# A change to a kernel

A Trainium2 kernel in Tile. Each change is traced through the code before it is run; then its result is given, and at the end why.

## The inputs

From the reference program:

~~~python
D_MODEL = 1024
BATCH = 1
SEQ = 2048
DEPTH = 1
GRID_W = 64
ATTN_HEADS = 8
HEAD_DIM = 64
ATTN_WIDTH = ATTN_HEADS * HEAD_DIM
WIN_ROWS = 8
WIN_COLS = 16
Q_COLS = 16
BAND_COLS = 2 * WIN_COLS
CONV_WIDTH = D_MODEL - ATTN_WIDTH
CONV_K = 31
IN_WIDTH = 3 * ATTN_WIDTH + 2 * CONV_WIDTH
N_EXPERTS = 16
EC_CAPACITY_FACTOR = 2
EXPERT_FF = 2048
NORM_EPS = 1e-6
kernel_name = "hybrid_natten_conformer_ec_moe_encoder"
_drawn_inputs = setup_inputs
def setup_inputs(seed: int = 0) -> dict:
    key = jax.random.key(seed)
    ks = jax.random.split(key, 20)
    f32 = jnp.float32
    nrm = lambda k, shape, scale: jax.random.normal(k, shape, f32) * scale
    gain = lambda k, shape: 1.0 + 0.02 * jax.random.normal(k, shape, f32)
    return {
        "x": jax.random.normal(ks[0], (BATCH, SEQ, D_MODEL), f32),
        "norm1_g": gain(ks[1], (DEPTH, D_MODEL)),
        "w_in": nrm(ks[2], (DEPTH, D_MODEL, IN_WIDTH), D_MODEL ** -0.5),
        "rpb": nrm(ks[3], (DEPTH, ATTN_HEADS, 2 * WIN_ROWS - 1, 2 * WIN_COLS - 1), 0.02),
        "conv_w": nrm(ks[4], (DEPTH, CONV_K, CONV_WIDTH), CONV_K ** -0.5),
        "conv_b": nrm(ks[5], (DEPTH, CONV_WIDTH), 0.02),
        "conv_ln_g": gain(ks[6], (DEPTH, CONV_WIDTH)),
        "conv_ln_b": nrm(ks[7], (DEPTH, CONV_WIDTH), 0.02),
        "attn_out_g": gain(ks[8], (DEPTH, ATTN_WIDTH)),
        "conv_out_g": gain(ks[9], (DEPTH, CONV_WIDTH)),
        "w_out": nrm(ks[10], (DEPTH, D_MODEL, D_MODEL), (2 * DEPTH * D_MODEL) ** -0.5),
        "norm2_g": gain(ks[11], (DEPTH, D_MODEL)),
        "w_router": nrm(ks[12], (DEPTH, D_MODEL, N_EXPERTS), D_MODEL ** -0.5),
        "w_gate": nrm(ks[13], (DEPTH, N_EXPERTS, D_MODEL, EXPERT_FF), D_MODEL ** -0.5),
        "w_up": nrm(ks[14], (DEPTH, N_EXPERTS, D_MODEL, EXPERT_FF), D_MODEL ** -0.5),
        "w_down": nrm(ks[15], (DEPTH, N_EXPERTS, EXPERT_FF, D_MODEL), (2 * DEPTH * EXPERT_FF) ** -0.5),
        "final_g": gain(ks[16], (D_MODEL,)),
    }
def setup_inputs(seed=0):
    import zlib
    import numpy as np
    out = dict(_drawn_inputs(seed))
    spreads = {}
    factors = {'norm1_g': 2.822,
     'rpb': 5.79,
     'conv_b': 3.305,
     'conv_ln_g': 4.918,
     'conv_ln_b': 5.644,
     'attn_out_g': 5.829,
     'conv_out_g': 5.747,
     'norm2_g': 5.831,
     'final_g': 2.859}
    for name, (base, spread) in spreads.items():
        noise = np.random.default_rng([zlib.crc32(name.encode()), seed]).standard_normal(out[name].shape)
        drawn = base * np.exp(spread * noise) if base else spread * noise
        out[name] = __import__('jax').numpy.asarray(drawn.astype(out[name].dtype))
    for name, factor in factors.items():
        out[name] = (out[name] * factor).astype(out[name].dtype)
    return out
~~~

## The kernel

This version passes the check below. Parts that the changes do not touch are left out, as marked.

~~~python
from contextlib import ExitStack
import concourse.bass as bass
import concourse.tile as tile
from concourse import mybir
from concourse.masks import make_identity
from concourse._compat import with_exitstack
F32 = mybir.dt.float32
F32R = mybir.dt.float32r
BF16 = mybir.dt.bfloat16
I32 = mybir.dt.int32
AF = mybir.ActivationFunctionType
ALU = mybir.AluOpType
AX = mybir.AxisListType
P = 128
T = 2048
D = 1024
H = 8
E = 16
FF = 2048
CAP = 256
EPS = 1e-6
NEG = -1.0e30
# ... lines 23 to 36 stand in the diff
PV_N = 144
C_ONES, C_TRI, C_IOTA, C_BASE, C_AUX = 0, 128, 256, 512, 528
C_N = 528 + 32
@with_exitstack
def kernel_body(
    ctx: ExitStack,
    tc: tile.TileContext,
    x: bass.AP,
    xT: bass.AP,
    w_in: bass.AP,
    tb: bass.AP,
    pv: bass.AP,
    rows: bass.AP,
# ... lines 50 to 56 left out
):
    nc = tc.nc
    ctx.enter_context(tc.manual_schedule())
    const = ctx.enter_context(tc.tile_pool(name="const", bufs=1))
    dram = ctx.enter_context(tc.tile_pool(name="dram", bufs=1, space=bass.MemoryType.DRAM))
    psum = ctx.enter_context(tc.tile_pool(name="psum", bufs=8, space=bass.MemoryType.PSUM))
    tiny = ctx.enter_context(tc.tile_pool(name="tiny", bufs=4))
# ... lines 64 to 69 left out
    def slot(shape, dt=F32):
        return big.tile(shape, dt, tag="s", name=uid("s"))
    def e2(shape, dt=F32):
        return sm.tile(shape, dt, tag="e2", name=uid("e"))
    def col(n=1, dt=F32, tag="c"):
        return tiny.tile([P, n], dt, tag=f"{tag}{n}", name=uid("c"))
    def bank(shape, dt=F32):
        return psum.tile(shape, dt, tag="b", name=uid("b"))
    pe = [None]
    def mm(o, l, r, start, stop):
        pe[0] = nc.tensor.matmul(o, l, r, start=start, stop=stop)
    def tr(o, i, idt):
        pe[0] = nc.tensor.transpose(o, i, idt)
    def load(dst, src):
        i = nc.sync.dma_start(dst, src)
        tc.add_manual_dep(
            i.ins, pe[0].ins.name, mybir.DependencyInfo(mybir.DependencyClass.Sync, mybir.DependencyReason.DATA),
            reason="load order",
        )
    def mm3(o, lh, ll, rh, rl, start, stop):
        mm(o, lh, rh, start, False)
        mm(o, lh, rl, False, False)
        mm(o, ll, rh, False, stop)
    def split(hi, lo, src):
        nc.scalar.activation(hi, src, AF.Copy)
        nc.vector.tensor_tensor(lo, src, hi.bitcast(F32), op=ALU.subtract)
    ident = const.tile([P, P], F32, name="ident")
    make_identity(nc, ident)
    pv_sb = const.tile([P, PV_N], F32, tag="pv", name="pv_sb")
# ... lines 99 to 104 stand in the diff
        a = col(k)
        nc.vector.tensor_scalar(a, ss, 1.0 / n, EPS, op0=ALU.mult, op1=ALU.add)
        r = col(k)
        nc.gpsimd.tensor_tensor(out=r, in0=a, in1=nhalf[:, :k], op=ALU.pow)
        return r
    qh_scr = dram.tile([H * 64, T], F32R, name="qh_scr")
# ... lines 111 to 117 stand in the diff
    h2_scr = dram.tile([T, D], F32, name="h2_scr")
    hT = []
    def load_xT(c):
        ts_ = []
        for dh in range(2):
            t = slot([P, 4, 512])
            nc.sync.dma_start(
                t, xT[dh * 512 : (dh + 1) * 512, c * 512 : (c + 1) * 512].rearrange("(a p) t -> p a t", p=P)
            )
            ts_.append(t)
        return ts_
    def load_x(c):
        ts_ = []
        for hf in range(2):
            t = slot([P, 2, D])
            r0 = c * 512 + hf * 256
            nc.sync.dma_start(t, x[r0 : r0 + 256, :].rearrange("(a p) d -> p a d", p=P))
            ts_.append(t)
        return ts_
    def norm_scale(xs):
        ms = col(4, tag="ms")
        for j in range(4):
            t = xs[j // 2][:, j % 2, :]
            nc.scalar.activation(t, t, AF.Square, accum_out=ms[:, j : j + 1])
        return rsqrt_mean(ms, D, 4)
    def spread(r):
        rb = bank([P, 512])
        for j in range(4):
            tr(rb[:, j * P : (j + 1) * P], r[:, j : j + 1].to_broadcast([P, P]), ident)
        return rb
    def norm_apply(c, xt, rb):
        parts = [(slot([P, 4, 512], F32R), slot([P, 4, 512], F32R)) for _ in xt]
        def rest(k):
            dh, bs = k // 2, slice(2 * (k % 2), 2 * (k % 2) + 2)
            hi, lo = parts[dh]
            eng = nc.gpsimd if k == POOL_LO and c else nc.vector
            eng.tensor_tensor(out=lo[:, bs], in0=xt[dh][:, bs], in1=hi[:, bs].bitcast(F32), op=ALU.subtract)
        for k in range(4):
            dh, b = divmod(k, 2)
            v = xt[dh]
            for a in range(2 * b, 2 * b + 2):
                g = pv_sb[:, PV_G1 + dh * 4 + a : PV_G1 + dh * 4 + a + 1]
                nc.vector.scalar_tensor_tensor(v[:, a, :], v[:, a, :], g, rb, op0=ALU.mult, op1=ALU.mult)
            bs = slice(2 * b, 2 * b + 2)
            nc.scalar.activation(parts[dh][0][:, bs], v[:, bs], AF.Copy)
            if k:
                rest(k - 1)
        rest(3)
        hT.append(parts)
    def load_w(*cols):
        raw = const.tile([P, 8, 256], F32, tag="ab", name=uid("raw"))
        n = 256 // len(cols)
        for s, f0 in enumerate(cols):
# ... lines 171 to 174 left out
    def split_w(raw, s, eng=None):
        w = slot([P, 2, 8, P], F32R)
        v = raw[:, :, s * P : (s + 1) * P]
        nc.scalar.activation(w[:, 0], v, AF.Copy)
        (eng or nc.gpsimd).tensor_tensor(out=w[:, 1], in0=v, in1=w[:, 0].bitcast(F32), op=ALU.subtract)
        return w
    def proj(ps, w, c, permute=False):
        for d in range(8):
# ... lines 183 to 186 left out
            mm3(ps, w[:, 0, d, :], w[:, 1, d, :], rh, rl, d == 0, d == 7)
    fill, later = [], []
    now, credit = [0], [0.0]
    def pump(t):
        now[0] += t
        credit[0] += t
        while fill and credit[0] >= fill[0][0]:
            cost, f = fill.pop(0)
# ... lines 195 to 198 left out
        while later and later[0][0] <= now[0]:
            later.pop(0)[1]()
    def conv_block(i, u):
        a = slot([P, T])
        tap_w = lambda k: pv_sb[:, PV_CW + i * 31 + k : PV_CW + i * 31 + k + 1]
        def first():
            nc.vector.tensor_scalar(
                a, u, tap_w(15), pv_sb[:, PV_CB + i : PV_CB + i + 1], op0=ALU.mult, op1=ALU.add
            )
        def tap(k):
            sh = k - 15
            s, e = max(0, -sh), T - max(0, sh)
            nc.vector.scalar_tensor_tensor(
                a[:, s:e], u[:, s + sh : e + sh], tap_w(k), a[:, s:e], op0=ALU.mult, op1=ALU.add
            )
        def to_tokens(b):
            ps = bank([P, 4, P])
            for j in range(4):
                tr(ps[:, j, :], a[:, (b * 4 + j) * P : (b * 4 + j + 1) * P], ident)
            st = e2([P, 4, P])
            nc.scalar.activation(st, ps, AF.Copy)
            nc.scalar.dma_start(dw_scr[b, :, :, i * P : (i + 1) * P], st)
# ... lines 221 to 223 left out
        return [(1.3, first)] + [(2.3, lambda k=k: tap(k)) for k in range(31) if k != 15] + [(0, finish)]
    def a_or_g(w, c):
        ps = bank([P, 512])
        proj(ps, w, c)
        return ps
    def gate_a(i, u, wa, wg, c, between=None):
        pg = a_or_g(wg, c)
        sg = e2([P, 512])
# ... lines 232 to 235 left out
        nc.vector.tensor_tensor(u[:, c * 512 : (c + 1) * 512], pa, sg, op=ALU.mult)
    def q_part(b, w, c):
        ps = bank([P, 512])
        proj(ps, w, c, permute=True)
        hi, lo = e2([P, 512], F32R), e2([P, 512], F32R)
        nc.scalar.activation(hi, ps, AF.Copy, scale=0.125)
        nc.vector.scalar_tensor_tensor(lo, ps, 0.125, hi.bitcast(F32), op0=ALU.mult, op1=ALU.subtract)
        cs = slice(c * 512, (c + 1) * 512)
        nc.sync.dma_start(qh_scr[b * P : (b + 1) * P, cs].bitcast(F32), hi.bitcast(F32))
        nc.sync.dma_start(ql_scr[b * P : (b + 1) * P, cs].bitcast(F32), lo.bitcast(F32))
    def k_part(b, w, c):
        ps = bank([P, 512])
        proj(ps, w, c)
        hi, lo = e2([P, 512], F32R), e2([P, 512], F32R)
        split(hi, lo, ps)
        cs = slice(c * 512, (c + 1) * 512)
        nc.sync.dma_start(kh_scr[b * P : (b + 1) * P, cs].bitcast(F32), hi.bitcast(F32))
        nc.sync.dma_start(kl_scr[b * P : (b + 1) * P, cs].bitcast(F32), lo.bitcast(F32))
    def v_part(hh, wh, wl, t):
        c, j = divmod(t, 4)
        ps = bank([P, 256])
        for d in range(8):
# ... lines 258 to 271 stand in the diff
        for scr, o in ((qh_scr, (h % 2) * 64), (ql_scr, (1 - h % 2) * 64)):
# ... lines 273 to 279 stand in the diff
            load(kl.bitcast(F32), kl_scr[h * 64 : (h + 2) * 64, :].bitcast(F32))
# ... lines 281 to 296 stand in the diff
        kind, i = jobs[n]
        if kind == "a":
            raws[n] = load_w(2048 + i * P, 1536 + i * P)
        elif kind == "v":
            raws[n] = load_w(1024 + i * 256)
        elif i % 2 == 0:
            raws[n] = raws[n + 1] = load_w(512 * (kind == "k") + i * P)
    def prepare(n):
        kind, i = jobs[n]
        raw = raws.pop(n)
        if kind == "v":
            wh, wl = slot([P, 8, 256], F32R), slot([P, 8, 256], F32R)
            nc.scalar.activation(wh, raw, AF.Copy)
            nc.gpsimd.tensor_tensor(out=wl, in0=raw, in1=wh.bitcast(F32), op=ALU.subtract)
            ws[n] = (wh, wl)
# ... lines 312 to 327 left out
    u = slot([P, T])
# ... lines 329 to 341 left out
    for n, (kind, i) in enumerate(jobs):
        if n + 1 < len(jobs):
            fetch(n + 1)
        w = ws.pop(n)
        if kind == "a":
            u = slot([P, T])
        for c in range(4):
            if c == 2 and n + 1 < len(jobs):
                prepare(n + 1)
            if kind == "a":
                gate_a(i, u, w[1], w[0], c)
                pump(9.4)
            elif kind == "v":
                if i == 1 and c == 3:
                    break
                for t in range(4):
                    v_part(i, *w, c * 4 + t)
                    pump(2.5)
                if i == 1:
                    if c == 0:
# ... lines 362 to 375 stand in the diff
        ymv[c] = col(8, tag="mv")
        load(ys[c], dw_scr[c])
    def conv_stats(c, t):
        bst = col(6, tag="bs")
        nc.vector.bn_stats(bst, ys[c][:, t])
        nc.vector.bn_aggr(ymv[c][:, 2 * t : 2 * t + 2], bst)
    def conv_rstd(c):
        ymv[c, "r"] = rsqrt_mean(ymv[c].rearrange("p (r k) -> p r k", k=2)[:, :, 1], 1.0, 4)
    def conv_norm(c, t):
        y = ys[c][:, t]
        nc.vector.tensor_scalar(
            y, y, ymv[c][:, 2 * t : 2 * t + 1], ymv[c, "r"][:, t : t + 1], op0=ALU.subtract, op1=ALU.mult
        )
        nc.gpsimd.tensor_tensor(out=y, in0=y, in1=ln_gb[:, 0], op=ALU.mult)
        nc.gpsimd.tensor_tensor(out=y, in0=y, in1=ln_gb[:, 1], op=ALU.add)
    def conv_store(c):
        nc.gpsimd.dma_start(y_scr[c], ys[c])
    def wo_load(b):
        raw = slot([P, 2, D])
        load(raw, w_out[b * 256 : (b + 1) * 256, :].rearrange("(e p) f -> p e f", p=P))
        wo[b] = [None, None, raw]
    def wo_lead(b, s, k):
        if wo[b][0] is None:
            wo[b][0:2] = slot([P, 2, D], F32R), slot([P, 2, D], F32R)
        hi, lo, raw = (v[:, s, k * 512 : (k + 1) * 512] for v in wo[b])
        nc.gpsimd.tensor_scalar(hi, raw, pv_sb[:, PV_OG + b * 2 + s : PV_OG + b * 2 + s + 1], None, op0=ALU.mult)
    def wo_rest(b, s, k):
# ... lines 403 to 421 stand in the diff
        khv = kh.rearrange("p (r c) -> p r c", c=64)[:, r0 : r0 + nr, c0 : c0 + ncol]
# ... lines 423 to 488 stand in the diff
    def stage_y(t):
        ym[t] = e2([P, 512])
        nc.sync.dma_start(ym[t], y_scr[t // 4, :, t % 4])
    def stage_z(t):
        nc.scalar.activation(ym[t], ym[t], AF.Silu)
        junk = e2([P, 512])
# ... lines 495 to 510 stand in the diff
            m = slot([P, 2, 2, 4, P], F32R)
            mc[t], mc[t + 1] = m[:, 0], m[:, 1]
        m = mc[t]
        ps = bank([P, 4, P])
# ... lines 515 to 531 stand in the diff
            r2s[t] = rsqrt_mean(ss[:, 0:1], D)
    def stage_h(t):
        xt = xm[t]
        nc.sync.dma_start(acc[t * P : (t + 1) * P, :], xt[:, 0])
        nc.vector.scalar_tensor_tensor(xt[:, 1], xt[:, 0], r2s.pop(t), g2, op0=ALU.mult, op1=ALU.mult)
        nc.sync.dma_start(h2_scr[t * P : (t + 1) * P, :], xt[:, 1])
    def stage_d(t):
        xt = xm.pop(t)
        if t % 2 == 0:
            hts[t] = slot([P, 2, 8, P])
            hts[t + 1] = hts[t][:, 1]
            hts[t] = hts[t][:, 0]
        ht = hts[t]
        for b in range(2):
            ps = bank([P, 4, P])
            for j in range(4):
                tr(ps[:, j, :], xt[:, 1, (b * 4 + j) * P : (b * 4 + j + 1) * P], ident)
            if b == 0:
                nc.scalar.activation(ht[:, 0:4], ps, AF.Copy)
            else:
                nc.vector.tensor_copy(ht[:, 4:8], ps)
    def stage_r(t):
        ht = hts.pop(t)
        lg = bank([P, E])
        for d in range(8):
            mm(lg, ht[:, d], wr[:, d, :], d == 0, d == 7)
        mx = col()
        nc.vector.tensor_reduce(mx, lg, axis=AX.X, op=ALU.max)
        ex = col(E, tag="ex")
        nc.vector.tensor_scalar(ex, lg, mx, None, op0=ALU.subtract)
        nc.gpsimd.tensor_tensor(out=ex, in0=euler, in1=ex, op=ALU.pow)
        exs[t] = ex
    def stage_s(t):
        ex = exs.pop(t)
        sx = col()
        nc.vector.tensor_reduce(sx, ex, axis=AX.X, op=ALU.add)
        rx = col()
        nc.vector.reciprocal(rx, sx)
        nc.vector.tensor_scalar(aff[:, t, :], ex, rx, None, op0=ALU.mult)
    row0, rk, wins = [], [], {}
    def stage_k(t):
        if t == 0:
            row0.append(slot([P, 16, P]))
            rk.append(bank([P, 16]))
            mm(rk[0], ones16, zero16, True, False)
        a = aff[:, t, 0:1]
        ps = bank([P, P])
        tr(ps, a.to_broadcast([P, P]), ident)
        row = row0[0][:, t]
        nc.scalar.activation(row, ps, AF.Copy)
        w = []
        for k in range((t + 7) // 8):
            n = min(8, t - 8 * k)
            g = e2([P, 8, P], BF16)
            nc.vector.tensor_scalar(
                g[:, :n], row0[0][:, 8 * k : 8 * k + n], a, None, op0=ALU.is_lt, op1=ALU.add,
                accum_out=cnt[:, t, k : k + 1],
            )
            w += [g[:, j] for j in range(n)]
        eq, g = e2([P, P]), e2([P, P], BF16)
        nc.vector.scalar_tensor_tensor(eq, row, a, tri, op0=ALU.is_equal, op1=ALU.mult)
        nc.vector.scalar_tensor_tensor(g, row, a, eq, op0=ALU.is_lt, op1=ALU.add)
        wins[t] = w + [g]
    def stage_l(t):
# ... lines 596 to 602 stand in the diff
    for c in range(4):
        o = 12 * c
        on(o, lambda c=c: conv_load(c))
        for t in range(4):
            on(o + 7 + t, lambda c=c, t=t: conv_stats(c, t))
            on(o + 12 + t, lambda c=c, t=t: conv_norm(c, t))
        on(o + 10, lambda c=c: conv_rstd(c))
        on(o + 16, lambda c=c: conv_store(c))
    for b in range(4):
        on((58, 66, 90, 106)[b], lambda b=b: wo_load(b))
        for n in range(4):
# ... lines 614 to 655 stand in the diff
    nc.vector.tensor_copy(small[:, 0 : 2 * P], cs_t[:, C_ONES : C_ONES + 2 * P])
    ones16, tri = small[:, 0:P], small[:, P : 2 * P]
    levels = const.tile([P, 15], I32, name="levels")
    nc.vector.tensor_copy(levels, cs_t[:, C_IOTA + 1 : C_IOTA + 16])
    zero16 = small[:, 2 * P : 2 * P + 16]
    nc.vector.memset(zero16, 0.0)
    cnt = const.tile([P, 16, 2], F32, name="cnt")
    nc.vector.memset(cnt, 0.0)
    def gate_parts(ts_, e0, g):
        rest = e2([P, 16, g])[:, ts_]
        av = aff[:, ts_, e0 : e0 + g]
        gv = [aux[:, ts_, e0 : e0 + g, 2 + k] for k in range(3)]
        nc.vector.tensor_copy(gv[0], av)
        nc.vector.tensor_tensor(rest, av, gv[0], op=ALU.subtract)
        nc.vector.tensor_copy(gv[1], rest)
        nc.vector.tensor_tensor(gv[2], rest, gv[1], op=ALU.subtract)
    def route(e0, g, bits):
        thr = const.tile([P, g], I32, name=uid("thr"))
# ... lines 674 to 677 left out
        def offer(b, nb):
# ... lines 679 to 682 left out
            nc.vector.tensor_tensor(
                cand, thr[:, :].unsqueeze(1).to_broadcast([P, k, g]), lv[:, :].unsqueeze(2).to_broadcast([P, k, g]),
                op=ALU.bitwise_or,
            )
            ge = e2([P, k, g, 16], BF16)
            nc.vector.tensor_tensor(
                ge, aff[:, :, e0 : e0 + g].rearrange("p t e -> p e t").unsqueeze(1).to_broadcast([P, k, g, 16]),
                cand.bitcast(F32).unsqueeze(3).to_broadcast([P, k, g, 16]), op=ALU.is_ge,
            )
            red = tiny.tile([P, k, g], BF16, tag=f"red{e0}", name=uid("rd"), bufs=2)
            with nc.allow_low_precision("counts up to 16"):
                nc.vector.tensor_reduce(red, ge, axis=AX.X, op=ALU.add)
            state["red"] = red
        def count(b, nb):
            tot = bank([P, (1 << nb) - 1, g])
            mm(tot, ones16, state["red"], True, True)
            state["tot"] = tot
        def take(b, nb):
# ... lines 701 to 704 left out
            with nc.allow_low_precision("counts up to 15"):
                nc.vector.tensor_reduce(keep, kf.rearrange("p k g -> p g k"), axis=AX.X, op=ALU.add)
# ... lines 707 to 709 left out
        while b:
            nb = min(bits, b)
            b -= nb
            def step(b=b, nb=nb, prev=prev):
                if prev is None:
# ... lines 715 to 721 left out
        def choose():
            take(*prev)
            sel = e2([P, 2, 17, g], BF16)
            state["sel"] = sel
            for k, op in ((0, ALU.is_gt), (1, ALU.is_equal)):
                nc.vector.tensor_tensor(
                    sel[:, k, 0:16], av, thr.bitcast(F32).unsqueeze(1).to_broadcast([P, 16, g]), op=op,
                )
            nc.vector.memset(sel[:, :, 16], 0.0)
        def before():
            sel = state["sel"]
            pre = bank([P, 2, 17, g])
            mm(pre, tri, sel, True, False)
            for t in range(16):
                mm(
                    pre[:, :, t + 1 : 17], ones16, sel[:, :, t].unsqueeze(2).to_broadcast([P, 2, 16 - t, g]),
# ... lines 738 to 740 left out
        def place():
# ... lines 742 to 744 left out
            pg, pe_, ke = e2([P, 16, g]), e2([P, 16, g]), e2([P, 16, g])
            nc.vector.scalar_tensor_tensor(pg, pre[:, 0, 0:16], -BIG, sel[:, 0, 0:16], op0=ALU.add, op1=ALU.mult)
            nc.vector.tensor_tensor(pe_, pre[:, 1, 0:16], ngt[:, :].unsqueeze(1).to_broadcast([P, 16, g]), op=ALU.add)
            nc.vector.scalar_tensor_tensor(ke, pe_, float(CAP), sel[:, 1, 0:16], op0=ALU.is_lt, op1=ALU.mult)
            nc.vector.scalar_tensor_tensor(pe_, pe_, -BIG, ke, op0=ALU.add, op1=ALU.mult)
            nc.vector.scalar_tensor_tensor(slots[:, :, e0 : e0 + g], pg, BIG, pe_, op0=ALU.add, op1=ALU.add)
            gate_parts(slice(0, 16), e0, g)
        return steps + [(choose, before), (place, lambda: None)]
    ids, gates, hot = {}, {}, {}
    def one_hot(e, ts_):
        if e not in hot:
            hot[e] = slot([P, 16, 256], BF16)
        for t in ts_:
            nc.vector.tensor_scalar(hot[e][:, t], iota, slots[:, t, e : e + 1], None, op0=ALU.is_equal)
    def make_list(e):
        oh = hot.pop(e)
        lp = bank([P, 2, 8])
        for hf in range(2):
            for t in range(16):
                mm(lp[:, hf, 0:5], oh[:, t, hf * P : (hf + 1) * P], aux[:, t, e, :], t == 0, t == 15)
        ls = col(12, tag="ls")
        l3 = ls.rearrange("p (h k) -> p h k", h=2)
        nc.vector.tensor_copy(l3[:, :, 0:5], lp[:, :, 0:5])
        idx = [col(1, I32, tag="idx") for _ in range(2)]
        for hf in range(2):
            nc.vector.scalar_tensor_tensor(
                idx[hf], l3[:, hf, 0:1], float(P), l3[:, hf, 1:2], op0=ALU.mult, op1=ALU.add
            )
        gt = col(2, tag="gt")
        nc.vector.tensor_tensor(gt, l3[:, :, 3], l3[:, :, 4], op=ALU.add)
        nc.vector.tensor_tensor(gt, gt, l3[:, :, 2], op=ALU.add)
        ids[e], gates[e] = idx, gt
    xs_raw, xsT = {}, {}
    def gather_rows(dst, src, idx):
        for hf in range(2):
            nc.gpsimd.indirect_dma_start(
                out=dst[:, hf, :], out_offset=None, in_=src,
                in_offset=bass.IndirectOffsetOnAxis(ap=idx[hf][:, :1], axis=0),
            )
    def gather(e):
        xs_raw[e] = slot([P, 2, D])
        gather_rows(xs_raw[e], h2_scr[:, :], ids[e])
    def turn(e, b):
        if b == 0:
            xsT[e] = (slot([P, 8, 256], F32R), slot([P, 8, 256], F32R))
        hi, lo = xsT[e]
        ps = bank([P, 2, 256])
        for hf in range(2):
            for j in range(2):
                d = b * 2 + j
                tr(ps[:, j, hf * P : (hf + 1) * P], xs_raw[e][:, hf, d * P : (d + 1) * P], ident)
        split(hi[:, b * 2 : b * 2 + 2], lo[:, b * 2 : b * 2 + 2], ps)
    raw_w, hl_w = {}, {}
    def load_part(u, part):
        e, k = divmod(u, 8)
        fs = slice(k * 256, (k + 1) * 256)
        if part < 2:
            raw = slot([P, 8, 256])
            load(raw, (w_gate, w_up)[part][e][:, fs].rearrange("(d p) f -> p d f", p=P))
        else:
            raw = slot([P, 2, D])
            load(raw, w_down[e][fs, :].rearrange("(c p) m -> p c m", p=P))
        raw_w[u, part] = raw
    def split_part(u, part, k):
        if k == 0:
            shape = [P, 8, 256] if part < 2 else [P, 2, D]
            hl_w[u, part] = (slot(shape, F32R), slot(shape, F32R))
        split(*(v.rearrange("p a b -> p (a b)")[:, k * 1024 : (k + 1) * 1024] for v in (*hl_w[u, part], raw_w[u, part])))
        if k == 1 and 0 < u < NU - 2:
            load_part(u + 2, part)
    hid = {}
    accs = {}
    def up_chunk(e, j):
        u = e * 8 + j // 2
        xh, xl = xsT[e]
        fs = slice((j % 2) * P, (j % 2 + 1) * P)
        ps = bank([P, 2, 256])
        for i in range(2):
            wh, wl = hl_w[u, i]
            for d in range(8):
                mm3(ps[:, i], wh[:, d, fs], wl[:, d, fs], xh[:, d], xl[:, d], d == 0, d == 7)
        return ps
    def act_chunk(e, j, ps):
        s = e2([P, 256])
        nc.scalar.activation(s, ps[:, 0], AF.Silu)
        nc.vector.tensor_tensor(s, s, ps[:, 1], op=ALU.mult)
        h = e2([P, 2, 256], F32R)
        split(h[:, 0], h[:, 1], s)
        hid[e, j] = h
    def down_chunk(e, j):
        if j == 0:
            accs[e] = [bank([P, 512]) for _ in range(4)]
        h = hid.pop((e, j))
        wh, wl = hl_w[e * 8 + j // 2, 2]
        for m in range(2):
            ms = slice(m * P, (m + 1) * P)
            for n in range(2):
                ns = slice(n * 512, (n + 1) * 512)
                mm3(
                    accs[e][m * 2 + n], h[:, 0, ms], h[:, 1, ms], wh[:, j % 2, ns], wl[:, j % 2, ns],
                    j == 0, j == 15,
                )
    def finish_expert(e):
        eo = slot([P, 2, D])
        for m in range(2):
            for n in range(2):
                dst = eo[:, m, n * 512 : (n + 1) * 512]
                g = gates[e][:, m : m + 1]
                if n == 0:
                    nc.scalar.activation(dst, accs[e][m * 2 + n], AF.Copy, scale=g)
                else:
                    nc.vector.tensor_scalar(dst, accs[e][m * 2 + n], g, None, op0=ALU.mult)
            nc.gpsimd.indirect_dma_start(
                out=acc[:, :], out_offset=bass.IndirectOffsetOnAxis(ap=ids[e][m][:, :1], axis=0),
                in_=eo[:, m, :], in_offset=None, compute_op=ALU.add,
# ... lines 860 to 866 stand in the diff
        if t + 3 < 16:
# ... lines 868 to 894 stand in the diff
            stage_k(t - 2)
        stage_c(t, 1)
        if t >= 1:
            stage_r(t - 1)
        if t >= 2:
            stage_l(t - 2)
        if t >= 11:
            load_part(*((0, 0), (0, 1), (0, 2), (1, 0), (1, 1))[t - 11])
    base = e2([P, 48])
    nc.sync.dma_start(base, cst[:, C_BASE : C_BASE + 48])
    load_part(1, 2)
    stage_h(15)
    tables = const.tile([P, 4 * D], BF16, tag="ab", name="tables")
    iota = tables[:, 0:256]
    aux = tables[:, 256 : 256 + 16 * E * 5].rearrange("p (t e k) -> p t e k", t=16, e=E)
    slots = tables[:, 256 + 16 * E * 5 : 256 + 16 * E * 7].bitcast(F32).rearrange("p (t e) -> p t e", e=E)
# ... lines 911 to 913 left out
    nc.vector.tensor_copy(
        aux[:, :, :, 0:2], base[:, 16:48].rearrange("p (t k) -> p t k", k=2).unsqueeze(2).to_broadcast([P, 16, E, 2]),
    )
    stage_k(14)
    gate_parts(slice(0, 15), 0, 1)
# ... lines 919 to 925 left out
    c0 = col(16, tag="ct")
    nc.vector.tensor_tensor(c0, cnt[:, :, 0], cnt[:, :, 1], op=ALU.add)
    nc.vector.tensor_tensor(c0, base[:, 0:16], c0, op=ALU.subtract)
    nc.vector.tensor_tensor(slots[:, :, 0], c0, rk[0], op=ALU.add)
    one_hot(0, range(16))
    gate_parts(slice(15, 16), 0, 1)
# ... lines 932 to 937 left out
    for part in range(3):
        load_part(2, part)
    todo, early = {}, {}
    def at(j, f, when=todo):
        when.setdefault(j, []).append(f)
    def steps_at(j, steps):
        for k, (f, g) in enumerate(steps):
            at(j + k, f)
            at(j + k + 1, g, early)
# ... lines 947 to 949 left out
    def final_load(t):
        y = slot([P, 2, D])
        nc.sync.dma_start(y[:, 0], acc[t * P : (t + 1) * P, :])
        fin[t] = y
    def final_norm(t):
        y = fin[t]
        ss = col(2, tag="ss")
        nc.scalar.activation(y[:, 1], y[:, 0], AF.Square, accum_out=ss[:, 0:1])
        fin[t, "r"] = rsqrt_mean(ss[:, 0:1], D)
    def final_store(t):
        y = fin.pop(t)
        nc.vector.scalar_tensor_tensor(y[:, 1], y[:, 0], fin.pop((t, "r")), last["fg"], op0=ALU.mult, op1=ALU.mult)
        nc.sync.dma_start(out[t * P : (t + 1) * P, :], y[:, 1])
    last = {}
    def last_begin():
        last["fg"] = slot([P, D])
        nc.sync.dma_start(last["fg"], rows[T : T + D].partition_broadcast(P))
        last["mine"] = slot([P, 2, D])
        gather_rows(last["mine"], acc[:, :], ids[E - 1])
    for e in range(1, E):
        j = (e - 1) * 16 + {1: 9, 2: 10}.get(e, 4)
        at(j, lambda e=e: one_hot(e, range(8)))
        at(j + 1, lambda e=e: one_hot(e, range(8, 16)))
        at(j + 2, lambda e=e: make_list(e))
        at(j + 2, lambda e=e: gather(e))
        for b in range(4):
            at(e * 16 - 2 + b // 2, lambda e=e, b=b: turn(e, b))
    at((E - 1) * 16 + 1, last_begin)
    for t in range(16):
        j = (E - 1) * 16 + 2 + t * 3 // 4
        at(j, lambda t=t: final_load(t))
        at(j + 1, lambda t=t: final_norm(t))
        at(j + 2, lambda t=t: final_store(t))
    for jj in range(E * 16 + 1):
        e, j = divmod(jj, 16)
        u = jj // 2
        ps = up_chunk(e, j) if e < E else None
        for f in early.pop(jj, []):
# ... lines 988 to 990 left out
        if jj:
            down_chunk(*divmod(jj - 1, 16))
# ... lines 993 to 996 left out
        for f in todo.pop(jj, []):
# ... lines 998 to 1002 left out
    mine, fg = last["mine"], last["fg"]
    res = slot([P, 2, D])
    for m in range(2):
        ss = col(2, tag="fs")
        for n in range(2):
            ns = slice(n * 512, (n + 1) * 512)
# ... lines 1009 to 1021 left out
def _bias_index():
# ... lines 1023 to 1026 left out
    for cv, ncol in enumerate(CV_COLS):
        cb, c0 = ((0, 0), (1, 8), (3, 40))[cv]
        off = TB_OFF[cv]
        for rv, nr in enumerate(RV_ROWS):
            rg, r0 = ((0, 0), (1, 4), (3, 20))[rv]
            q_r, q_c = (rg * 8 + qr)[:, None, None], (cb * 16 + qc)[:, None, None]
            k_r, k_c = (r0 + np.arange(nr))[None, :, None], (c0 + np.arange(ncol))[None, None, :]
            rs = np.clip(q_r - 4, 0, 24)
            cs = np.clip(q_c - 8, 0, 48)
            ok = (k_r >= rs) & (k_r < rs + 8) & (k_c >= cs) & (k_c < cs + 16)
            at = (k_r - q_r + 7) * 31 + (k_c - q_c + 15)
# ... lines 1038 to 1100 left out
~~~

## The check

Each version is built for the chip and then run in the instruction-level simulator with its race detector on. The run must end, and the outputs must be finite and agree with the reference within bounds. A version can fail by a data race, a semaphore race, a deadlock, NaN or inf, wrong values, a read of memory that it has not written, or a refusal by the build. The simulator fills memory that was never written with NaN and refuses most reads of bytes that still belong to an earlier tile. Tile gives a tile its slot at its first write; tiles of one tag take their slots in the order in which the code first writes them, while other ready work may be reordered; a deadlock over slots is found when the kernel is built. The race detector takes semaphore waits and drains, with what follows from them, as order. Queue order serves between TensorE's matmuls and transposes, except in the row-tile case below; on another engine it does not order a compute instruction's write after an earlier compute instruction's read, whatever the distance. It also counts as data races, when nothing orders them, two engines on one PSUM bank and 32-partition quadrant, reads included; two matmuls from different row tiles of one tiling mode into one bank and quadrant; and two Pool instructions in which different Q7 cores both read or both write the same 16 partitions, the cores being counted from each operand's start partition. A wait on an engine's compute instruction covers its earlier compute instructions. Most reads of SBUF or PSUM bytes last written under another tensor's name are refused, padding included.

## Change 1, to the kernel above

~~~diff
--- before.py
+++ after.py
@@ -23,14 +23,14 @@
 BIG = 1024.0
 EULER = 2.718281828459045
 N_SLOTS = 22
-PT_DVE = 2
-PT_END = 116
+NORM_POOL = 2
 POOL_LO = 1
 LAG = 9
 RG = [(0, 0, 12), (1, 4, 16), (1, 12, 16), (2, 20, 12)]
 RV_ROWS = [12, 16, 12]
 CB = [(0, 0, 24), (1, 8, 32), (1, 24, 32), (2, 40, 24)]
 CV_COLS = [24, 32, 24]
+CBO = [0, 3, 1, 2]
 TB_OFF = [0, 1920, 960]
 TB_W = 3200
 PV_G1, PV_CW, PV_CB, PV_OG = 0, 8, 132, 136
@@ -99,6 +99,8 @@
     nc.sync.dma_start(pv_sb, pv)
     nhalf = const.tile([P, 8], F32, name="nhalf")
     nc.gpsimd.memset(nhalf, -0.5)
+    one = const.tile([P, 1], F32, name="one")
+    nc.gpsimd.memset(one, 1.0)
     euler = const.tile([P, E], F32, name="euler")
     nc.gpsimd.memset(euler, EULER)
     def rsqrt_mean(ss, n, k=1):
@@ -111,7 +113,7 @@
     ql_scr = dram.tile([H * 64, T], F32R, name="ql_scr")
     kh_scr = dram.tile([H * 64, T], F32R, name="kh_scr")
     kl_scr = dram.tile([H * 64, T], F32R, name="kl_scr")
-    v_scr = dram.tile([H, 4, 64, 8, 64], F32, name="v_scr")
+    v_scr = dram.tile([H, 4, 64, 8, P], F32R, name="v_scr")
     dw_scr = dram.tile([4, P, 4, 512], F32, name="dw_scr")
     y_scr = dram.tile([4, P, 4, 512], F32, name="y_scr")
     acc = dram.tile([T, D], F32, name="acc")
@@ -258,14 +260,16 @@
             lh = hT[c][d // 4][0][:, d % 4, j * P : (j + 1) * P]
             ll = hT[c][d // 4][1][:, d % 4, j * P : (j + 1) * P]
             mm3(ps, lh, ll, wh[:, d, :], wl[:, d, :], d == 0, d == 7)
-        st = e2([P, 4, 64])
-        nc.scalar.activation(st, ps.rearrange("p (h d) -> p h d", h=4), AF.Copy)
+        st = e2([P, 4, P], F32R)
+        parts = st.rearrange("p (a b) (k d) -> p a (b k) d", b=2, k=2)
+        split(parts[:, :, 0::3], parts[:, :, 1:3], ps.rearrange("p (a b d) -> p a b d", a=2, b=2))
         r0 = 2 * (t % 2)
         nc.scalar.dma_start(
-            v_scr[hh * 4 : (hh + 1) * 4, r0 : r0 + 2, :, t // 2, :].rearrange("h r c d -> (r c) h d"), st
+            v_scr[hh * 4 : (hh + 1) * 4, r0 : r0 + 2, :, t // 2, :].rearrange("h r c d -> (r c) h d").bitcast(F32),
+            st.bitcast(F32),
         )
     heads = {}
-    tbs = {}
+    tbs, vts = {}, {}
     def load_qk(h):
         qt = slot([P, T], F32R)
         hs = slice(h * 64, (h + 1) * 64)
@@ -273,7 +277,7 @@
             load(qt[o : o + 64].bitcast(F32), scr[hs].bitcast(F32))
         kh = slot([P, T], F32R)
         load(kh.bitcast(F32), kh_scr[hs].bitcast(F32).unsqueeze(0).to_broadcast([2, 64, T]))
-        heads[h] = [qt, kh, None, None]
+        heads[h] = [qt, kh, None]
     def load_kl(h):
         if h % 2 == 0:
             kl = slot([P, T], F32R)
@@ -281,16 +285,17 @@
         else:
             kl = heads[h - 1][2]
         heads[h][2] = kl
-    def load_v(h):
-        vt = slot([P, 32, 64])
-        for cb, (_, c0, ncol) in enumerate(CB):
-            load(vt[: 4 * ncol, cb * 8 : cb * 8 + 8, :], v_scr[h, :, c0 : c0 + ncol])
-        heads[h][3] = vt
-    def load_tb(h):
-        for k, (o, w) in enumerate(((0, TB_OFF[1]), (TB_OFF[1], TB_W - TB_OFF[1]))):
-            t = slot([P, w])
-            load(t, tb[h, :, o : o + w])
-            tbs[h, k] = t
+    def load_v(h, k):
+        vt = slot([P, 2, 8, P], F32R)
+        for j, cb in enumerate(CBO[2 * k : 2 * k + 2]):
+            _, c0, ncol = CB[cb]
+            load(vt[: 4 * ncol, j].bitcast(F32), v_scr[h, :, c0 : c0 + ncol].bitcast(F32))
+            vts[h, cb] = vt[:, j]
+    def load_tb(h, k):
+        o, w = ((0, TB_OFF[1]), (TB_OFF[1], TB_W - TB_OFF[1]))[k]
+        t = slot([P, w])
+        load(t, tb[h, :, o : o + w])
+        tbs[h, k] = t
     jobs = [("q", 1), ("a", 1), ("q", 2), ("q", 3), ("a", 2), ("k", 0), ("k", 1), ("a", 3), ("k", 2), ("k", 3), ("v", 0), ("v", 1)]
     ws, raws = {}, {}
     def fetch(n):
@@ -362,14 +367,15 @@
                         load_qk(0)
                         load_kl(0)
                     elif c == 1:
-                        load_tb(0)
-                        load_v(0)
+                        load_tb(0, 0)
+                        load_tb(0, 1)
+                        load_v(0, 0)
             else:
                 (q_part if kind == "q" else k_part)(i, w[0], c)
                 pump(4.4)
         if kind == "a":
             fill += conv_block(i, u)
-    attn = [slot([P, 4, 512]) for _ in range(4)]
+    attn = [slot([P, T]) for _ in range(4)]
     ys, ymv, wo = {}, {}, {}
     def conv_load(c):
         ys[c] = slot([P, 4, 512])
@@ -403,19 +409,18 @@
         hi, lo, raw = (v[:, s, k * 512 : (k + 1) * 512] for v in wo[b])
         g = pv_sb[:, PV_OG + b * 2 + s : PV_OG + b * 2 + s + 1]
         nc.vector.scalar_tensor_tensor(lo, raw, g, hi.bitcast(F32), op0=ALU.mult, op1=ALU.subtract)
-    tiles = [(h, rg, cb) for h in range(H) for rg in range(4) for cb in range(4)]
-    st_p, st_pt, sums, outs = {}, {}, {}, {}
-    asq, ara = {}, {}
+    tiles = [(h, cb, rg) for h in range(H) for cb in CBO for rg in range(4)]
+    st_p, st_ps, pts, sums, outs = {}, {}, {}, {}, {}
     def scores(i):
-        h, rg, cb = tiles[i]
+        h, cb, rg = tiles[i]
         cv, c0, ncol = CB[cb]
         rv, r0, nr = RG[rg]
-        if cb == 0:
-            sums[h, rg] = (col(4, tag="nm"), col(4, tag="rs"))
+        if rg == 0:
+            sums[h, cb] = (col(4, tag="nm"), col(4, tag="rs"))
         bt = tbs[h, cv % 2]
         boff = TB_OFF[cv] % TB_OFF[1] + sum(RV_ROWS[:rv]) * ncol
         n = nr * ncol
-        qt, kh, kl, vt = heads[h]
+        qt, kh, kl = heads[h]
         off = (h % 2) * 64
         qs = slice((rg * 4 + cb) * P, (rg * 4 + cb + 1) * P)
         ps = bank([P, 512])
@@ -423,66 +428,78 @@
         klv = kl.rearrange("p (r c) -> p r c", c=64)[off : off + 64, r0 : r0 + nr, c0 : c0 + ncol]
         mm(ps[:, :n], qt[:, qs], khv, True, False)
         mm(ps[:, :n], qt[off : off + 64, qs], klv, False, True)
-        nm, rs_ = sums[h, rg]
+        nm, rs_ = sums[h, cb]
         s = e2([P, 512])
         nc.vector.tensor_tensor_reduce(
             out=s[:, :n], in0=ps[:, :n], in1=bt[:, boff : boff + n], scale=-1.0, scalar=3.0e38,
-            op0=ALU.add, op1=ALU.min, accum_out=nm[:, cb : cb + 1],
+            op0=ALU.add, op1=ALU.min, accum_out=nm[:, rg : rg + 1],
         )
         nc.scalar.activation(
-            s[:, :n], s[:, :n], AF.Exp, bias=nm[:, cb : cb + 1], scale=-1.0, accum_out=rs_[:, cb : cb + 1]
+            s[:, :n], s[:, :n], AF.Exp, bias=nm[:, rg : rg + 1], scale=-1.0, accum_out=rs_[:, rg : rg + 1]
         )
         st_p[i] = s
+    def normed(i):
+        h, cb, rg = tiles[i]
+        n = RG[rg][2] * CB[cb][2]
+        s, rs_ = st_p[i], sums[h, cb][1]
+        ri = col(1, tag="ri")
+        nc.vector.reciprocal(ri, rs_[:, rg : rg + 1])
+        eng = nc.gpsimd if i % NORM_POOL else nc.vector
+        eng.tensor_scalar(s[:, :n], s[:, :n], ri, None, op0=ALU.mult)
+    def places(v, rg):
+        if rg == 0:
+            return v[:, 0:5:2].unsqueeze(1)
+        if rg == 3:
+            return v[:, 11:16:2].unsqueeze(1)
+        return v[:, 3 + (rg - 1) * 4 : 9 + (rg - 1) * 4].rearrange("p (a b) q -> p a b q", a=2)[:, :, 0::2]
     def transposes(i):
-        h, rg, cb = tiles[i]
+        h, cb, rg = tiles[i]
         nk = 4 * CB[cb][2]
         nch = RG[rg][2] // 4
         s = st_p.pop(i)
-        ps = bank([P, 512])
+        ps = bank([P, 4, P])
         for c in range(nch):
-            tr(ps[:nk, c * P : (c + 1) * P], s[:, c * nk : (c + 1) * nk], ident)
-        pt = e2([P, 512])
-        if i % 5 < PT_DVE or i >= PT_END:
-            nc.vector.tensor_copy(pt[:nk, : nch * P], ps[:nk, : nch * P])
-        else:
-            nc.scalar.activation(pt[:nk, : nch * P], ps[:nk, : nch * P], AF.Copy)
-        st_pt[i] = pt
+            tr(ps[:nk, c], s[:, c * nk : (c + 1) * nk], ident)
+        if rg == 0:
+            pts[h, cb] = (slot([P, 16, P], F32R), slot([P, 16, P], F32R))
+        hi, lo = (places(v[:nk], rg) for v in pts[h, cb])
+        src = ps[:nk, :nch].rearrange("p (a b) q -> p a b q", b=nch // hi.shape[1])
+        nc.scalar.activation(hi, src, AF.Copy)
+        st_ps[i] = (hi, lo, src)
+    def rests(i):
+        hi, lo, src = st_ps.pop(i)
+        nc.vector.tensor_tensor(lo, src, hi.bitcast(F32), op=ALU.subtract)
     def values(i):
-        h, rg, cb = tiles[i]
+        h, cb, k = tiles[i]
         nk = 4 * CB[cb][2]
-        rc0, nch = RG[rg][1] // 4, RG[rg][2] // 4
-        pt = st_pt.pop(i)
-        vt = heads[h][3]
-        if cb == 0:
-            outs[h, rg] = bank([P, 4, 64])
-        o = outs[h, rg]
-        for c in range(nch):
-            mm(
-                o[:, cb], pt[:nk, c * P : (c + 1) * P], vt[:nk, cb * 8 + rc0 + c, :], c == 0, c == nch - 1,
-            )
-        if cb == 3:
-            ri = col(4, tag="ri")
-            nc.vector.reciprocal(ri, sums[h, rg][1])
-            nc.vector.tensor_tensor(
-                attn[rg][:, :, h * 64 : (h + 1) * 64], o, ri[:, :].unsqueeze(2).to_broadcast([P, 4, 64]), op=ALU.mult
-            )
-    def attn_sumsq(rg, cb):
-        if cb == 0:
-            asq[rg] = col(4, tag="as")
-        junk = e2([P, 512])
-        nc.scalar.activation(junk, attn[rg][:, cb], AF.Square, accum_out=asq[rg][:, cb : cb + 1])
-    def attn_rms(rg):
-        ara[rg] = rsqrt_mean(asq[rg], 512, 4)
-    def attn_scale(rg, cb):
-        eng = nc.gpsimd if rg < 1 else nc.vector
-        eng.tensor_scalar(attn[rg][:, cb], attn[rg][:, cb], ara[rg][:, cb : cb + 1], None, op0=ALU.mult)
+        if k == 0:
+            outs[h, cb] = bank([P, 4, P])
+        o, vt = outs[h, cb], vts[h, cb]
+        for g in ((0, 1, 2), (3, 4), (5, 6), (7,))[k]:
+            r0, nr = ((0, 1), (0, 2), (0, 2), (1, 2), (1, 2), (2, 2), (2, 2), (3, 1))[g]
+            at = 15 if g == 7 else 2 * g
+            for p, part in enumerate(pts[h, cb]):
+                nc_mm = nc.tensor.matmul(
+                    o[:, r0 : r0 + nr], vt[:nk, g], part[:nk, at : at + nr],
+                    start=g == 0 and p == 0, stop=g == 7 and p == 1, skip_group_check=True,
+                )
+                pe[0] = nc_mm
+        if k == 3:
+            del pts[h, cb]
+            a = (h % 2) * 64
+            mine, rest = slice(a, a + 64), slice(64 - a, 128 - a)
+            t = e2([P, 4, P])
+            nc.scalar.activation(t[mine], o[rest], AF.Copy)
+            dst = attn[h // 2][mine].rearrange("p (r b c) -> p r b c", b=4, c=16)[:, :, cb]
+            ov, tv = (v[mine].rearrange("p g (r c) -> p (g r) c", c=16) for v in (outs.pop((h, cb)), t))
+            nc.vector.tensor_tensor(dst, ov, tv, op=ALU.add)
     gains = const.tile([P, 2 * D], F32, tag="ab", name="gains")
     nc.scalar.dma_start(gains, rows[0:2048].partition_broadcast(P))
     ln_gb, g2 = gains[:, 0:D].rearrange("p (a d) -> p a d", a=2), gains[:, D : 2 * D]
     wr = const.tile([P, 8, E], F32, name="wr")
     nc.scalar.dma_start(wr, w_router.rearrange("p (d e) -> p d e", d=8))
     aff = const.tile([P, 16, E], F32, name="aff")
-    ma, mc, ym, yr, xm, hts, r2s, exs = {}, {}, {}, {}, {}, {}, {}, {}
+    ma, mc, ym, yr, xm, hts, r2s, exs, asq, ara = {}, {}, {}, {}, {}, {}, {}, {}, {}, {}
     def stage_x(t):
         xm[t] = slot([P, 2, D])
         nc.sync.dma_start(xm[t][:, 0], x[t * P : (t + 1) * P, :])
@@ -495,16 +512,22 @@
         ss = col(2, tag="ys")
         nc.scalar.activation(junk, ym[t], AF.Square, accum_out=ss[:, 0:1])
         yr[t] = rsqrt_mean(ss[:, 0:1], 512)
-    def stage_w(t):
-        nc.vector.tensor_scalar(ym[t], ym[t], yr.pop(t), None, op0=ALU.mult)
-    def stage_a(rg, cb):
-        if cb == 0:
-            ma[rg] = (slot([P, 4, 512], F32R), slot([P, 4, 512], F32R))
-        ps = bank([P, 4, P])
-        for j in range(4):
-            tr(ps[:, j, :], attn[rg][:, cb, j * P : (j + 1) * P], ident)
-        hi, lo = (v.rearrange("p j (r k c) -> p j r k c", r=8, k=4)[:, :, :, cb] for v in ma[rg])
-        split(hi, lo, ps.rearrange("p j (r c) -> p j r c", r=8))
+    def stage_a(u):
+        ts_ = slice(u * 256, (u + 1) * 256)
+        m = slot([P, 2, 4, 256], F32R)
+        sq = [e2([P, 2, 256]) for _ in range(2)]
+        for b in range(4):
+            nc.scalar.activation(m[:, 0, b], attn[b][:, ts_], AF.Copy)
+            nc.vector.tensor_tensor(m[:, 1, b], attn[b][:, ts_], m[:, 0, b].bitcast(F32), op=ALU.subtract)
+            nc.scalar.activation(sq[b // 2][:, b % 2], attn[b][:, ts_], AF.Square)
+        for t in range(2):
+            ma[2 * u + t] = m[:, :, :, t * P : (t + 1) * P]
+            asq[2 * u + t] = [sq[b // 2][:, b % 2, t * P : (t + 1) * P] for b in range(4)]
+    def stage_q(t):
+        ps = bank([P, 2])
+        for b, q in enumerate(asq.pop(t)):
+            mm(ps[:, 0:1], q, one, b == 0, b == 3)
+        ara[t] = rsqrt_mean(ps[:, 0:1], 512)
     def stage_b(t):
         y = ym.pop(t)
         if t % 2 == 0:
@@ -515,17 +538,19 @@
         for j in range(4):
             tr(ps[:, j, :], y[:, j * P : (j + 1) * P], ident)
         split(m[:, 0], m[:, 1], ps)
-    def stage_c(t, n, halfway=None):
-        mh, ml = ma[t // 4]
-        ts_, ns = slice((t % 4) * P, (t % 4 + 1) * P), slice(n * 512, (n + 1) * 512)
-        ps = bank([P, 512])
-        for e in range(8):
-            if e == 4 and halfway:
-                halfway()
-            wh, wl = wo[e // 2][0:2]
-            lh, ll = (mh[:, e, ts_], ml[:, e, ts_]) if e < 4 else (mc[t][:, 0, e - 4], mc[t][:, 1, e - 4])
-            mm3(ps, lh, ll, wh[:, e % 2, ns], wl[:, e % 2, ns], e == 0, e == 7)
-        nc.vector.tensor_tensor(xm[t][:, 0, ns], ps, xm[t][:, 0, ns], op=ALU.add)
+    def stage_c(t, n, first=0):
+        ns = slice(n * 512, (n + 1) * 512)
+        for part in range(2):
+            ps = bank([P, 512])
+            for e in range(4):
+                wh, wl = wo[(0 if part else 2) + e // 2][0:2]
+                lh, ll = (v[:, k, e] for v in ((ma if part else mc)[t],) for k in range(2))
+                mm3(ps, lh, ll, wh[:, e % 2, ns], wl[:, e % 2, ns], e == 0, e == 3)
+            if part == 0 and n == 0:
+                stage_q(t)
+            nc.vector.scalar_tensor_tensor(
+                xm[t][:, 0, ns], ps, (ara if part else yr)[t], xm[t][:, 0, ns], op0=ALU.mult, op1=ALU.add
+            )
         if n:
             ss = col(2, tag="ss")
             nc.scalar.activation(xm[t][:, 1], xm[t][:, 0], AF.Square, accum_out=ss[:, 0:1])
@@ -596,7 +621,7 @@
         for j, g in enumerate(wins.pop(t)):
             mm(rk[0][:, j : j + 1], g, ones16[:, 0:1], False, j == t == 15)
     NT_ = len(tiles)
-    LS, LT = 4, 2
+    LS, LT = 6, 2
     beside = {}
     def on(i, *fs):
         beside.setdefault(i, []).extend(fs)
@@ -614,42 +639,45 @@
             i = (68, 76, 98, 114)[b] + (2 * n if b < 3 else n)
             on(i, lambda b=b, n=n: wo_lead(b, n // 2, n % 2))
             on(i + 2, lambda b=b, n=n: wo_rest(b, n // 2, n % 2))
-    for cb in range(4):
-        on(116 + cb, lambda cb=cb: attn_sumsq(0, cb))
-        on(120 + cb, lambda cb=cb: attn_scale(0, cb))
-        on(123 + cb, lambda cb=cb: stage_a(0, cb))
-    on(119, lambda: attn_rms(0))
     on(112, lambda: stage_y(0), lambda: stage_y(1))
-    on(114, lambda: stage_x(0))
-    on(116, lambda: stage_x(1))
+    on(119, lambda: stage_x(0))
+    on(121, lambda: stage_x(1))
     on(120, lambda: stage_y(2))
     on(124, lambda: stage_z(0))
     on(125, lambda: stage_z(1))
-    on(126, lambda: stage_w(0))
-    on(127, lambda: stage_w(1))
+    on(127, lambda: stage_b(0))
     for i in range(-LS, NT_):
-        if i < 0:
+        if -4 <= i < 0:
             v_part(1, *w, 16 + i)
             pump(100)
-        if i + LS < NT_:
-            h, rg, cb = tiles[i + LS]
-            k = rg * 4 + cb
+        if 0 <= i + LT < NT_:
+            transposes(i + LT)
+        j = i + LS
+        if j < NT_:
+            h, k = divmod(j, 16)
+            if k == 3:
+                load_v(h, 1)
             if h + 1 < H:
-                if k == 1:
-                    load_tb(h + 1)
                 if k == 3:
                     load_qk(h + 1)
                 if k == 5:
                     load_kl(h + 1)
-                if k == 7:
-                    load_v(h + 1)
-            scores(i + LS)
+                if k == 8:
+                    load_tb(h + 1, 0)
+                if k == 13:
+                    load_v(h + 1, 0)
+            if h and k == 0:
+                load_tb(h, 1)
+            scores(j)
+        if 0 <= j - 1 < NT_:
+            normed(j - 1)
         if 0 <= i + LT < NT_:
-            transposes(i + LT)
+            rests(i + LT)
         if i >= 0:
             values(i)
         for f in beside.pop(i, []):
             f()
+    stage_a(0)
     cs_t = e2([P, 512])
     nc.sync.dma_start(cs_t, cst[:, 0:512])
     small = const.tile([P, 2 * PV_N], BF16, tag="pv", name="small")
@@ -860,7 +888,6 @@
             )
     NU = E * 8
     order = [(p_, k) for p_ in range(3) for k in range(2)]
-    stage_c(0, 0, lambda: stage_b(0))
     for t in range(0, 16):
         if t + 2 < 16:
             stage_x(t + 2)
@@ -868,27 +895,15 @@
             stage_y(t + 3)
         if t + 1 < 16:
             stage_b(t + 1)
-        rg, tt = t // 4 + 1, t % 4
-        if rg < 4:
-            for cb in ((), (0,), (1,), (2, 3))[tt]:
-                stage_a(rg, cb)
-            if tt == 0:
-                for cb in range(4):
-                    attn_sumsq(rg, cb)
-                attn_rms(rg)
+        if t % 2 == 1 and t < 15:
+            stage_a((t + 1) // 2)
         if t >= 1:
             stage_h(t - 1)
         if t + 2 < 16:
             stage_z(t + 2)
         if t >= 2:
             stage_s(t - 2)
-        if t:
-            stage_c(t, 0)
-        if t + 2 < 16:
-            stage_w(t + 2)
-        if rg < 4:
-            for cb in ((0,), (1,), (2, 3), ())[tt]:
-                attn_scale(rg, cb)
+        stage_c(t, 0)
         if t >= 1:
             stage_d(t - 1)
         if t >= 2:
~~~

### Trace

1. Diff walk.
   - Constants: PT_* go, and NORM_POOL, CBO and LS=6 come in. A const tile `one` is added.
   - `v_scr` widens to 128 columns of F32R. `v_part` stores a hi/lo pair per head.
   - `load_v` and `load_tb` take halves. `vts` uses tag "s".
   - `attn` becomes four [P, T] tiles, channels by tokens.
   - Tiles run (h, cb, rg). `normed`, `places` and `rests` are added. `pts` takes two "s" slots per (h, cb). `values` accumulates overlapping columns of one bank.
   - `stage_w` goes. `yr` and the new `ara` (from `stage_q`) are applied inside `stage_c`. `stage_a` works on 256 tokens.
   - In the t loop, `stage_a` runs at odd t and `stage_c(t, 0)` runs for every t.

2. `v_part` layout. "p (a b) (k d) -> p a (b k) d" gives indices b0k0, b0k1, b1k0, b1k1. `0::3` writes b0k0 and b1k1 (hi), and `1:3` writes the lo halves. Even heads are therefore [hi, lo] and odd heads [lo, hi]. In `values`, `a = (h % 2) * 64` puts `mine` on the hi half, and `t[mine]` takes the other half from `o[rest]`. The sum is the full product, with consistent head placement.

3. `places` against `values`.
   - rg 0 writes places 0, 2, 4; rg 1 writes 3, 5, 6, 8; rg 2 writes 7, 9, 10, 12; rg 3 writes 11, 13, 15.
   - `values` reads g0 at 0; g1 at 2,3; g2 at 4,5; g3 at 6,7; g4 at 8,9; g5 at 10,11; g6 at 12,13; g7 at 15. Place 14 is never read, and every other place has a writer.
   - k=0 needs rg 1, which `rests(i + 1)` supplied one trip earlier. k=2 needs rg 3, likewise written by then. No unwritten read appears.

4. Does the overlapping accumulation lose a part? Only g=0, p=0 has `start`, on column group 0. The Trainium skill's PSUM page states that a first matmul clears the bits of the whole bank, and a later one without the flag overwrites where the bit is clear and adds where it is set. g1 over columns 0 and 1 adds on 0 and overwrites 1; g3 then adds on 1 and overwrites 2. M=128 covers all quadrants, so the sums are right.

5. Operands of the new instructions. `normed` on Pool touches SBUF only. `rests` and the final add each take one PSUM input. The `stage_q` matmul contracts the squares with `one`, which was memset; `ps[:, 0:1]` is written over 4 matmuls and only that column is read. The bias halves match: cb 0 and 3 have cv 0 and 2, giving half 0; cb 1 and 2 give half 1. All closed.

6. "s" slots in the attention loop (N_SLOTS = 22; the pool line itself is left out). At i=110: wo 6 plus one raw, attn 4, qt/kh/kl 3, tb 2, v 3, pts 4 = 23. The 23rd is `lo`, first written by DVE in `rests(112)`. `values(111)` frees two pts and needs only `rests(111)`, issued at i=109. TensorE reaches it through `transposes(113)` and `scores(117)`, whose inputs are already made. With engines advancing separately this resolves, so it is pressure rather than a cycle.

7. The tiny pool: `tiny` has `bufs=4`, and `col()` with n=1 and the default tag names tag "c1". Its users include both tiles, `a` and `r`, of `rsqrt_mean(..., k=1)`. Before the change, `yr` was popped by `stage_w` soon after `stage_z`. Now `yr[t]` lives from `stage_z(t)` to its last read in `stage_c(t, 1)`. Do four slots still suffice?

8. First trip, by hand.
   - `stage_z(0)` at i=124 leaves yr0: 1 live. `stage_z(1)` at i=125 leaves yr1: 2 live.
   - `normed` uses tag "ri1", so it does not count here.
   - t=0: `stage_h` is skipped. `stage_z(2)` writes `a` (3) and then `r` (4); `a` dies after the pow. yr0, yr1, yr2: 3 live.
   - `stage_s` is skipped. `stage_c(0, 0)` calls `stage_q(0)`, whose `rsqrt_mean` writes `a`: 4 live.
   - `nc.gpsimd.tensor_tensor(out=r, in0=a, ...)` now needs a fifth slot, while `a` is still its own input.

9. Can one of the four be freed first?
   - `a` is released only after that pow.
   - yr1 and yr2 are read by `stage_c(1, ·)` and `stage_c(2, ·)`.
   - yr0 is read by DVE in `stage_c(0, 0)` part 0 and again in `stage_c(0, 1)` part 0.
   - Between those two reads on DVE stands `stage_c(0, 0)` part 1, with the scalar `ara[0]`, which is the blocked `r`. DVE waits for Pool's pow, Pool's pow waits for a "c1" slot, and yr0's slot waits for a DVE instruction behind the waiting one. That is a cycle.

10. Is there a way out? Only lifting `stage_c(0, 1)` part 0 ahead of part 1 of `stage_c(0, 0)` on DVE would break it. Its matmuls and its half of `xm[0]` do not depend on `ara`, so this is conceivable for a free scheduler. The body enters `tc.manual_schedule()`, which suggests that written order is kept on each engine; its exact rule is not printed. From t=2 the position is tighter still: three `yr` plus `sx` fill the tag when `reciprocal(rx, sx)` must write a fifth, before any `stage_c(t, ·)` read.

11. "s" slots at t=13: wo 8, attn 4 (all needed until `stage_a(7)`), ma 1, mc 2, xm 12–15 = 4, row0 1, weight loads 2 = 22. `stage_a(7)` asks for a 23rd on ACT, and its DVE subtractions stand in front of `stage_h(12)`, on which `stage_d(12)` and the release of xm[12] depend. `stage_c(13, 1)`, which would free ma and mc, comes after `stage_d(12)` on TensorE. This is a second cycle in written order, later than step 8's.

12. Weighing: layout, accumulation and coverage of memory hold. The longer life of `yr` beside `ara` overfills tag "c1" at t=0, and slot cycles are found while the kernel is built, before any value is computed. The `big` overflow at t=13 points the same way. The forecast is a deadlock over slots; the remaining doubt is how far the scheduler may reorder within one engine.

Verdict before the run: it deadlocks (chance of passing: 14 in 100).

### Result

The version deadlocked.

~~~text
DeadlockException: Deadlock detected!
Tile c1160_6534 (needed by I-6535, InstTensorTensor from kernel.py::110) is waiting for a slot of tag 'c1' of pool 'tiny' (bufs=4); all of that tag's slots are held by c1137_6434, c1142_6452, c1156_6512, c1159_6532.
If the tiles on a line above must be live at the same time, raise bufs= for their tag or give some of them another tag.
  line 1112, in kernel: with _tile.TileContext(nc) as tc:
~~~

## Trying a fix

Steps 8 and 9 found this: c1160 and I-6535 are `r` for `ara[0]` and its pow at line 110; c1159 is `a`, and c1137, c1142, c1156 are the three `yr`. Results get their own tag; step 11's slot cycle is mended by delaying two weight loads.

~~~diff
--- before.py
+++ after.py
@@ -107,5 +107,5 @@
         a = col(k)
         nc.vector.tensor_scalar(a, ss, 1.0 / n, EPS, op0=ALU.mult, op1=ALU.add)
-        r = col(k)
+        r = col(k, tag="r")
         nc.gpsimd.tensor_tensor(out=r, in0=a, in1=nhalf[:, :k], op=ALU.pow)
         return r
@@ -914,6 +914,7 @@
         if t >= 2:
             stage_l(t - 2)
-        if t >= 11:
-            load_part(*((0, 0), (0, 1), (0, 2), (1, 0), (1, 1))[t - 11])
+        if t >= 13:
+            for item in (((0, 0), (0, 1), (0, 2)), ((1, 0),), ((1, 1),))[t - 13]:
+                load_part(*item)
     base = e2([P, 48])
     nc.sync.dma_start(base, cst[:, C_BASE : C_BASE + 48])
~~~

Tag "r1" peaks at four: three `yr` plus `ara`; the previous `r2s` is read first. Tag "c1" keeps only short-lived tiles. At t=13 `stage_a(7)` now makes 21 "s" slots instead of 23, while the peak of 22 at odd `stage_d` fits exactly. The new tags add small SBUF space. The main risk is the "e2" count, whose limit is left out, and values that no run has yet reached. Chance of passing: 66 in 100.

The patched version passed the check.

The run confirms that both hunks together build and compute right values; the patched version was not run on a chip. The `r` tag cures the c1 fault. It gives four slots per new tag; a larger `bufs` on `tiny` was another place to mend. The delayed loads rest on step 11's reading of the left-out `big` line, and no run tested them alone. Load (0, 0) is issued two trips later and (0, 1) one. What the try calls the peak at odd `stage_d` is the slot taken at odd t by `stage_d(t - 1)`, whose own argument is even; at t=11 it is the 22nd by step 11's way of counting.

## Why change 1 failed

A slot is free for a new tile only after the last use of the tile that holds it, so that use must not wait for the blocked first write, whether through data, through an engine's order, or through both. Here the blocked write is on Pool, and the use that would free `yr[0]` stands on DVE behind an instruction that reads the blocked tile. The rule is Tile's slot allocation, and the message shows the slots still held. Before the change, `stage_w` read `yr` soon after `stage_z`, and no `ara` from `stage_q` shared the tag during `stage_c`.

On a chip. The build stops while the instructions are being ordered, so no program exists and nothing reaches a chip.

The trace in hindsight. The verdict before the run was right. One detail of step 3 is false: place 1, like place 14, has no writer. Neither place is read, so the step's finding stands. Steps 8 and 9 decided the case. The result settles step 10's doubt: no reordering on DVE rescued the build. That step's reading of `tc.manual_schedule()` was a guess, and the result fits it.

Steps 6 and 11 rest on the left-out line of pool `big`, taking 22 slots. Step 11's second cycle was never shown by a run, since the patched version holds both hunks. By that step's count, the patched version lacks it: the two weight loads are issued after `stage_a(7)`, which then takes the 21st slot.

To carry over. When a change defers the last use of a tile, recount its pool tag over the whole time that the tile lives, with every other tile of that tag, the temporaries of helpers included. Where the count exceeds the slots, check whether the use that frees a slot waits for the blocked write, on any chain of data and engine order.
